# A change to a kernel

A Trainium2 kernel in Tile for eight cores. Each change is traced through the code before it is run; then its result is given, and at the end why.

## The reference

~~~python
import jax, jax.numpy as jnp
from jax import lax
import numpy as np
D_MODEL = 1024
BATCH = 1
SEQ = 512
DEPTH = 2
N_META = 16
BLOCK_Q = 128
N_HEADS_SB = 8
N_HEADS_FOX = 8
HEAD_DIM = D_MODEL // (N_HEADS_SB + N_HEADS_FOX)
D_SB = N_HEADS_SB * HEAD_DIM
D_FOX = N_HEADS_FOX * HEAD_DIM
D_IN_ATTN = 3 * D_SB + 3 * D_FOX + N_HEADS_FOX
D_FF = 2816
POOL_WINDOWS = (2, 4, 8, 16)
N_POOL_GROUPS = len(POOL_WINDOWS)
POOL_GROUP = D_MODEL // N_POOL_GROUPS
RMS_EPS = 1e-6
N_EVEN = (DEPTH + 1) // 2
N_ODD = DEPTH // 2
kernel_name = "hybrid_stickbreak_fox_pool_macaron"
def rms_norm(x, g):
    xf = x.astype(jnp.float32)
    y = xf * lax.rsqrt(jnp.mean(xf * xf, axis=-1, keepdims=True) + RMS_EPS)
    return (y * g.astype(jnp.float32)).astype(x.dtype)
def swiglu(h, w_in, w_out):
    u = h @ w_in
    gate, up = u[..., :D_FF], u[..., D_FF:]
    return (jax.nn.silu(gate) * up) @ w_out
def attn_mixer(h, w_in, b_f, w_out):
    B, L, _ = h.shape
    proj = h @ w_in
    offs = np.cumsum([0, D_SB, D_SB, D_SB, D_FOX, D_FOX, D_FOX])
    def heads(i, n):
        t = proj[..., offs[i]:offs[i + 1]]
        return t.reshape(B, L, n, HEAD_DIM).transpose(0, 2, 1, 3)
    qa, ka, va = heads(0, N_HEADS_SB), heads(1, N_HEADS_SB), heads(2, N_HEADS_SB)
    qb, kb, vb = heads(3, N_HEADS_FOX), heads(4, N_HEADS_FOX), heads(5, N_HEADS_FOX)
    f_logit = proj[..., offs[6]:]
    log_f = jax.nn.log_sigmoid(f_logit.astype(jnp.float32) + b_f.astype(jnp.float32))
    c = jnp.cumsum(log_f, axis=1).transpose(0, 2, 1)
    scale = HEAD_DIM ** -0.5
    starts = [0] + list(range(N_META, L, BLOCK_Q))
    ends = starts[1:] + [L]
    out_sb, out_fox = [], []
    for q0, q1 in zip(starts, ends):
        tpos = jnp.arange(q0, q1)[:, None]
        spos = jnp.arange(q1)[None, :]
        strict = spos < tpos
        causal = spos <= tpos
        z = jnp.einsum('bhqd,bhkd->bhqk', qa[:, :, q0:q1], ka[:, :, :q1]).astype(jnp.float32) * scale
        log_not = jnp.where(strict, jax.nn.log_sigmoid(-z), 0.0)
        rest = lax.cumsum(log_not, axis=3, reverse=True) - log_not
        a_w = jnp.where(strict, jnp.exp(jax.nn.log_sigmoid(z) + rest), 0.0)
        out_sb.append(jnp.einsum('bhqk,bhkd->bhqd', a_w.astype(va.dtype), va[:, :, :q1]))
        s = jnp.einsum('bhqd,bhkd->bhqk', qb[:, :, q0:q1], kb[:, :, :q1]).astype(jnp.float32) * scale
        s = s + c[:, :, q0:q1, None] - c[:, :, None, :q1]
        p = jax.nn.softmax(jnp.where(causal, s, -jnp.inf), axis=-1)
        out_fox.append(jnp.einsum('bhqk,bhkd->bhqd', p.astype(vb.dtype), vb[:, :, :q1]))
    o_sb = jnp.concatenate(out_sb, axis=2).transpose(0, 2, 1, 3).reshape(B, L, D_SB)
    o_fox = jnp.concatenate(out_fox, axis=2).transpose(0, 2, 1, 3).reshape(B, L, D_FOX)
    return jnp.concatenate([o_sb, o_fox], axis=-1) @ w_out
def pool_mixer(h, w_pool, scale):
    B, L, _ = h.shape
    hf = h.astype(jnp.float32).reshape(B, L, N_POOL_GROUPS, POOL_GROUP)
    cs0 = jnp.concatenate([jnp.zeros((B, 1, N_POOL_GROUPS, POOL_GROUP), jnp.float32),
                           jnp.cumsum(hf, axis=1)], axis=1)
    t = jnp.arange(L)
    pooled = []
    for g, w in enumerate(POOL_WINDOWS):
        cg = cs0[:, :, g]
        upper = cg[:, 1:]
        lower = jnp.concatenate([jnp.zeros((B, w - 1, POOL_GROUP), jnp.float32),
                                 cg[:, :L - w + 1]], axis=1)
        cnt = jnp.minimum(t + 1, w).astype(jnp.float32)[None, :, None]
        pooled.append((upper - lower) / cnt - hf[:, :, g])
    p = jnp.stack(pooled, axis=2).astype(h.dtype)
    y = jnp.einsum('blgc,gcd->blgd', p, w_pool).reshape(B, L, D_MODEL)
    return y * scale
def setup_float32(seed: int = 0) -> dict:
    key = jax.random.key(0)
    ks = jax.random.split(key, 20)
    f32 = jnp.float32
    nrm = lambda k, shp, s: jax.random.normal(k, shp, f32) * s
    return {
        "x": nrm(ks[0], (BATCH, SEQ, D_MODEL), 1.0),
        "meta_tokens": nrm(ks[1], (N_META, D_MODEL), 1.0),
        "g_ffn1": 1.0 + nrm(ks[2], (DEPTH, D_MODEL), 0.02),
        "w_ffn1_in": nrm(ks[3], (DEPTH, D_MODEL, 2 * D_FF), D_MODEL ** -0.5),
        "w_ffn1_out": nrm(ks[4], (DEPTH, D_FF, D_MODEL), D_FF ** -0.5),
        "g_mix": 1.0 + nrm(ks[5], (DEPTH, D_MODEL), 0.02),
        "g_ffn2": 1.0 + nrm(ks[6], (DEPTH, D_MODEL), 0.02),
        "w_ffn2_in": nrm(ks[7], (DEPTH, D_MODEL, 2 * D_FF), D_MODEL ** -0.5),
        "w_ffn2_out": nrm(ks[8], (DEPTH, D_FF, D_MODEL), D_FF ** -0.5),
        "w_attn_in": nrm(ks[9], (N_EVEN, D_MODEL, D_IN_ATTN), D_MODEL ** -0.5),
        "b_forget": 2.0 + nrm(ks[10], (N_EVEN, N_HEADS_FOX), 0.1),
        "w_attn_out": nrm(ks[11], (N_EVEN, D_SB + D_FOX, D_MODEL), (D_SB + D_FOX) ** -0.5),
        "w_pool": nrm(ks[12], (N_ODD, N_POOL_GROUPS, POOL_GROUP, POOL_GROUP), POOL_GROUP ** -0.5),
        "pool_scale": 1.0 + nrm(ks[13], (N_ODD, D_MODEL), 0.02),
        "g_final": 1.0 + nrm(ks[14], (D_MODEL,), 0.02),
    }
def reference_float32(x, meta_tokens, g_ffn1, w_ffn1_in, w_ffn1_out, g_mix, g_ffn2,
              w_ffn2_in, w_ffn2_out, w_attn_in, b_forget, w_attn_out,
              w_pool, pool_scale, g_final):
    B = x.shape[0]
    meta = jnp.broadcast_to(meta_tokens[None].astype(x.dtype), (B, N_META, D_MODEL))
    h = jnp.concatenate([meta, x], axis=1)
    for layer in range(DEPTH):
        h = h + 0.5 * swiglu(rms_norm(h, g_ffn1[layer]), w_ffn1_in[layer], w_ffn1_out[layer])
        u = rms_norm(h, g_mix[layer])
        i = layer // 2
        if layer % 2 == 0:
            h = h + attn_mixer(u, w_attn_in[i], b_forget[i], w_attn_out[i])
        else:
            h = h + pool_mixer(u, w_pool[i], pool_scale[i])
        h = h + 0.5 * swiglu(rms_norm(h, g_ffn2[layer]), w_ffn2_in[layer], w_ffn2_out[layer])
    return rms_norm(h, g_final)[:, N_META:]
_drawn_inputs = setup_float32
def setup_float32(seed=0):
    import zlib
    import numpy as np
    out = dict(_drawn_inputs(seed))
    spreads = {}
    factors = {'g_ffn1': 4.646,
     'g_mix': 3.177,
     'g_ffn2': 5.957,
     'b_forget': 49.592,
     'pool_scale': 18.685,
     'g_final': 8.22}
    for name, (base, spread) in spreads.items():
        noise = np.random.default_rng([zlib.crc32(name.encode()), seed]).standard_normal(out[name].shape)
        drawn = base * np.exp(spread * noise) if base else spread * noise
        out[name] = __import__('jax').numpy.asarray(drawn.astype(out[name].dtype))
    for name, factor in factors.items():
        out[name] = (out[name] * factor).astype(out[name].dtype)
    return out
def setup_inputs():
    return {k: jnp.asarray(v).astype(jnp.bfloat16) for k, v in setup_float32(0).items()}
def reference(**inputs):
    out = reference_float32(**{k: v.astype(jnp.float32) for k, v in inputs.items()})
    return jax.tree.map(lambda v: v.astype(jnp.bfloat16), out)
~~~

## The kernel

This version passes the check below. Parts that the changes do not touch are left out, as marked.

~~~python
# ... lines 1 to 3 stand in the diff
ACT = mybir.ActivationFunctionType
ALU = mybir.AluOpType
AX = mybir.AxisListType
BF = mybir.dt.bfloat16
F32 = mybir.dt.float32
TH = 264
OWN = 33
HALO = 15
EXT = OWN + HALO
FF = 352
CH = [(0, 3), (3, 6), (6, 8)]
NEG = -1.0e30
# ... lines 16 to 23 left out
class K:
# ... lines 25 to 27 left out
    def pt(self, shape, dt, name, tag=None):
        if tag is None:
            return self.ph.tile(shape, dt, name=name)
        return self.ph.tile(shape, dt, name=name, tag=tag, bufs=2)
    def phase(self, name):
        return self.tc.tile_pool(name=name, bufs=1, reuse_waits="tile")
    def sb(self, shape, dt, name, tag=None, bufs=None):
        if tag is None:
            return self.one.tile(shape, dt, name=name)
        if shape[-1] in (EXT, 8 * HALO, TH + HALO):
            return self.ph.tile(shape, dt, name=name, tag=tag, bufs=2)
        return self.rot.tile(shape, dt, name=name, tag=tag)
    def ps(self, name, dt=F32, aux=False):
        n = 512 if dt == F32 else 1024
        pool = self.psx if aux else self.psm
        return pool.tile([128, n], dt, name=name, tag="x" if aux else "m")
    def evac(self, out, in_, scale=None):
        nc = self.nc
        self.alt ^= 1
        if self.alt:
            if scale is None:
                nc.scalar.copy(out, in_)
            else:
                nc.scalar.activation(out, in_, ACT.Copy, scale=scale)
        else:
            if scale is None:
                nc.vector.tensor_copy(out, in_)
            else:
                nc.vector.tensor_scalar(out, in_, scale, None, ALU.mult)
# ... lines 57 to 68 stand in the diff
        nc.vector.memset(self.oinv[:], 1.0 / 1024.0)
        self.eps = self.sb([1, 2, EXT], BF, "eps")
        nc.vector.memset(self.eps[:, 0, :], EPS_HI)
        nc.vector.memset(self.eps[:, 1, :], EPS_LO)
        zero = self.sb([128, 128], F32, "zero")
        g = nc.gpsimd
        nc.vector.memset(self.onesf[:], 1.0)
        nc.vector.memset(zero[:], 0.0)
        nc.vector.memset(self.ones[:], 1.0)
        nc.vector.memset(self.mones[:], -1.0)
# ... lines 79 to 87 stand in the diff
        nc, ins = self.nc, self.ins
        self.vt = vt = self.sb([64, 128], BF, "vt")
        self.vnames = ["f10", "f11", "m0", "m1", "f20", "f21", "ps", "fin"]
        for i, n in enumerate(("g_ffn1", "g_mix", "g_ffn2")):
            nc.scalar.dma_start(out=vt[16 * i:16 * i + 16, :], in_=ins[n].rearrange("l (c p) -> (l c) p", p=128))
        nc.scalar.dma_start(out=vt[48:56, :], in_=ins["pool_scale"][0].rearrange("(c p) -> c p", p=128))
        nc.scalar.dma_start(out=vt[56:64, :], in_=ins["g_final"].rearrange("(c p) -> c p", p=128))
    def vectors(self):
        nc = self.nc
        pv = self.ps("pv", BF, aux=True)
        nc.tensor.transpose(pv[:, 0:64], self.vt[:], self.ident[0:64, 0:64])
        gv = self.sb([128, 64], F32, "gv")
        nc.vector.tensor_copy(gv[:], pv[:, 0:64])
        self.g = {n: gv[:, 8 * i:8 * i + 8] for i, n in enumerate(self.vnames)}
    def win_load(self, name, layer, tag, split=8):
        nc = self.nc
        w = self.wp3.tile([128, 8, 704], BF, name=tag, tag="wi")
        src = self.ins[name][layer].rearrange("(c p) (t f) -> p c t f", p=128, t=2)
        step = 8 // split
        out = []
        def piece(c):
            def go():
                nc.sync.dma_start(out=w[:, c, :].rearrange("p (t f) -> p t f", t=2), in_=src[:, c, :, bass.ds(self.pid * FF, FF)])
            return w[0:1, c, 0:1], go
        return w, [piece(c) for c in range(8)]
    def wout_load(self, name, layer, tag):
        nc = self.nc
        w = self.wp3.tile([128, 3, 1024], BF, name=tag, tag="wo")
        src = self.ins[name][layer]
        def piece(m):
            n = min(128, FF - 128 * m)
            def go():
                nc.sync.dma_start(out=w[0:n, m, :], in_=src[128 * m:128 * m + n])
            return w[0:1, m, 0:1], go
        return w, [piece(m) for m in range(3)]
    def pump(self, n=1):
        for _ in range(n):
            if self.loads:
                touch, go = self.loads.pop(0)
                self.nc.vector.memset(touch, 0.0)
                go()
    def start(self):
# ... lines 130 to 134 left out
        nc.sync.dma_start(out=e[16:32], in_=x[bass.ds(((self.pid + 7) & 7) * OWN + 17, 16)])
        nc.sync.dma_start(out=e[32:49], in_=x[bass.ds(self.pid * OWN, 17)])
        nc.sync.dma_start(out=self.own[1][:], in_=x[bass.ds(self.pid * OWN + 248, OWN)])
    def selector(self):
        nc = self.nc
        si = self.sb([49, OWN], mybir.dt.int32, "si")
        nc.gpsimd.iota(si[:], [[-1, OWN]], base=0, channel_multiplier=1)
# ... lines 142 to 144 left out
        nc.gpsimd.iota(pi[:], [[1, 8]], base=0, channel_multiplier=0)
# ... lines 146 to 148 left out
        nc.vector.tensor_copy(self.pf[:], pq[:, bass.ds(self.pidv, 1)])
        off = self.sb([128, 1], F32, "off")
# ... lines 151 to 157 left out
        self.sel = self.sb([49, OWN], BF, "sel")
# ... lines 159 to 170 left out
        for _ in range(n):
# ... lines 172 to 178 left out
        for _ in range(2):
# ... lines 180 to 194 left out
    def ffn(self, key, rhs, w, wo, ext=None, tanh=False):
        nc = self.nc
        lo = 0 if ext is None else HALO
        act = self.sb([128, 3, TH + lo], BF, f"act{key}", tag=f"act{lo}")
        if ext == 0:
            nc.gpsimd.memset(act[:, :, 0:HALO], 0.0)
        elif ext == 1:
            nc.gpsimd.tensor_copy(act[0:96, :, 0:HALO], self.act0[0:96, :, TH:TH + HALO])
            nc.gpsimd.tensor_copy(act[96:128, 0:2, 0:HALO], self.act0[96:128, 0:2, TH:TH + HALO])
        self.act0 = act
        for m in range(3):
            n = min(128, FF - 128 * m)
            gp, up = self.ps(f"g{key}{m}"), self.ps(f"u{key}{m}")
            for dst, off in ((gp, 0), (up, FF)):
                for c in range(8):
                    o = off + 128 * m
                    nc.tensor.matmul(dst[0:n, 0:TH], w[:, c, o:o + n], rhs(c), start=c == 0, stop=c == 7)
                if off == 0:
                    yield
            self.glu(key, act[:, :, lo:TH + lo], m, gp, up, tanh)
            yield
        w_ = OWN + lo
        self.P[key] = P = [self.sb([128, 8, 4, w_], BF, f"P{key}{k}", tag=f"P{k}{w_}") for k in range(2)]
        for f in range(8):
            op = self.ps(f"o{key}{f}")
            for m in range(3):
                n = min(128, FF - 128 * m)
                nc.tensor.matmul(op[:, 0:TH + lo], wo[0:n, m, 128 * f:128 * f + 128], act[0:n, m, :], start=m == 0, stop=m == 2)
            a = op[:, 0:TH + lo]
            src = bass.AP(a.tensor, a.offset, [a.ap[0], [OWN, 8], [1, w_]])
            self.evac(P[f // 4][:, :, f % 4, :], src, 0.25 if tanh else 0.5)
            if f == 3:
                self.Q[key] = [self.reduce(key + "0", P[0], w_)]
            if f == 7:
                self.Q[key].append(self.reduce(key + "1", P[1], w_))
            yield
    def reduce(self, key, P, n):
        q = self.sb([128, 4 * n], BF, f"q{key}", tag=f"q{key[-1]}{n}")
        src = P[:].rearrange("p s c j -> p s (c j)")
        with self.tc.collective(replica_groups=G8, shared_outs=[q[:]], shared_ins=[P[:]], sems=1) as cc:
            (recv,) = cc.sems
            inc = cc.remote_dma_broadcast_einops(q[:], src, remote_sem=recv, reduce="R p S f -> S p f", op=ALU.add)
            cc.wait_inc(recv, inc, acquire=[q[:]], acquire_for_writing=[P[:]])
        return q[:].rearrange("p (c j) -> p c j", j=n)
    def mean_start(self, key, n):
        nc = self.nc
        sp = self.ps(f"ssp{key}", aux=True)
        for e in range(2):
            nc.tensor.matmul(sp[:, 0:n], self.ones[0:1, :], self.eps[0:1, e, 0:n], start=e == 0, stop=False, skip_group_check=True)
        return sp
    def absorb(self, key, h, Q, g, lo):
        nc = self.nc
        n = EXT - lo
        sq = self.sb([128, 8, n], BF, f"sq{key}", tag=f"sq{n}")
        hg = self.sb([128, 8, n], F32, f"hg{key}", tag=f"hg{n}")
        for k in range(2):
            c = slice(4 * k, 4 * k + 4)
            if Q is not None:
                nc.vector.tensor_tensor(h[:, c, lo:EXT], h[:, c, lo:EXT], Q[k], ALU.add)
            nc.scalar.activation(sq[:, c], h[:, c, lo:EXT], ACT.Square)
        nc.vector.tensor_tensor(hg[:], h[:, :, lo:EXT], g.unsqueeze(2).to_broadcast([128, 8, n]), ALU.mult)
        return sq, hg
    def normed(self, key, sq, hg, out):
        nc = self.nc
        n = sq.shape[2]
        sp = self.mean_start(key, n)
        for c in range(8):
            nc.tensor.matmul(sp[:, 0:n], self.oinv[:], sq[:, c, :], start=False, stop=c == 7, skip_group_check=True)
        rs = self.rstd(key, n, sp[:, 0:n])
        nc.vector.tensor_tensor(out, hg[:], rs[:].unsqueeze(1).to_broadcast([128, 8, n]), ALU.mult)
    def norm(self, key, h, g, lo, out):
        sq, hg = self.absorb(key, h, None, g, lo)
        self.normed(key, sq, hg, out)
    def gather(self, key, mine, n, tag="hn"):
        e = self.sb([128, 8, n], BF, f"e{key}", tag=f"{tag}{n}")
        with self.tc.collective(replica_groups=G8, shared_outs=[e[:]], sems=1) as cc:
            (recv,) = cc.sems
            inc = cc.remote_dma_broadcast_einops(e[:], mine, remote_sem=recv, repeat="R p f -> S p R f")
            cc.wait_inc(recv, inc, acquire=[e[:]])
        return e
    def norm_gather(self, key, h, g, pre=None, halo=False):
        nc = self.nc
        n = 8 * OWN
        sq, hg = pre or self.absorb(key, h, None, g, HALO)
        mine = self.sb([128, n], BF, f"mine{key}", tag="mine")
        self.normed(key, sq, hg, mine[:].rearrange("p (c j) -> p c j", j=OWN))
        e = self.gather(key, mine[:], n)
        if halo:
            hm = self.sb([128, 8 * HALO], BF, f"hm{key}", tag="hm")
            nc.vector.tensor_copy(hm[:].rearrange("p (c j) -> p c j", j=HALO), h[:, :, EXT - HALO:EXT])
            self.es[key[-1]] = self.gather("h" + key, hm[:], 8 * HALO, tag="eh")
        return e[:].rearrange("p r (c j) -> p r c j", j=OWN)
    def upd(self, h, q, lo):
        self.nc.vector.tensor_tensor(h[:, :, lo:EXT], h[:, :, lo:EXT], q, ALU.add)
# ... lines 289 to 309 stand in the diff
    def attn_bias(self):
        nc = self.nc
        self.bfb = self.sb([128, 1], BF, "bfb")
# ... lines 313 to 478 stand in the diff
        with self.tc.collective(replica_groups=G8, shared_outs=[ob[:]], sems=1) as cc:
            (recv,) = cc.sems
            inc = cc.remote_dma_broadcast_einops(ob[:], self.oT[h][:].rearrange("p (s j) -> p s j", j=OWN), remote_sem=recv, rearrange="R p S f -> S p R f")
            cc.wait_inc(recv, inc, acquire=[ob[:]])
        self.ob[h] = ob
    def oproj(self, h):
        nc = self.nc
        ob = self.ob[h]
        p = self.ps(f"op{h}")
        for f in range(8):
            for r in range(8):
                nc.tensor.matmul(p[:, OWN * f:OWN * f + OWN], self.wo[:, r, 128 * f:128 * f + 128], ob[:, r, :], start=r == 0, stop=r == 7)
        self.upd(self.h[h], p[:, 0:TH].rearrange("p (c j) -> p c j", j=OWN), HALO)
# ... lines 492 to 497 left out
    def pool_setup(self):
# ... lines 499 to 501 left out
        nc.gpsimd.iota(ti[:], [[1, OWN]], base=1, channel_multiplier=0)
        nc.vector.tensor_copy(t1[:], ti[:])
        pf = self.sb([128, 1], F32, "pf33")
        nc.vector.tensor_scalar(pf[:], self.pf[:], float(OWN), None, ALU.mult)
        nc.vector.tensor_scalar(t1[:], t1[:], pf[:], None, ALU.add)
        self.rc = [self.sb([128, 8, OWN], F32, f"rc{h}") for h in range(2)]
        for g in range(4):
            w = float(2 << g)
            for k in range(2):
                nc.vector.tensor_scalar(self.rc[0][:, 2 * g + k, :], t1[:], w, None, ALU.min)
            nc.vector.memset(self.rc[1][:, 2 * g:2 * g + 2, :], 1.0 / w)
        nc.vector.reciprocal(self.rc[0][:], self.rc[0][:])
    def pool_bufs(self):
        nc = self.nc
        self.hz = self.pt([128, 2, 9, 8 * HALO], BF, "hz")
        nc.vector.memset(self.h[0][:, :, 0:HALO], 0.0)
        nc.gpsimd.memset(self.hz[:, 0, 0, :], 0.0)
    def halo_res(self, h, e):
# ... lines 520 to 524 left out
        nc.vector.tensor_copy(self.h[h][:, :, 0:HALO], z[:, h, bass.ds(self.pidv, 1), :].rearrange("p o (c j) -> p (o c) j", j=HALO))
    def pool(self, h, pre):
        nc = self.nc
        u = self.pt([128, 8, EXT], F32, f"u{h}", tag="u")
        self.normed(f"pl{h}", pre[0], pre[1], u[:])
        s2 = self.pt([128, 8, EXT], F32, f"s2{h}", tag="s2")
        s4 = self.pt([128, 6, EXT], F32, f"s4{h}", tag="s4")
        s8 = self.pt([128, 4, EXT], F32, f"s8{h}", tag="s8")
        s16 = self.pt([128, 2, EXT], F32, f"s16{h}", tag="s16")
        def add(o, i, sh):
            lo = 2 * sh - 1
            nc.vector.tensor_tensor(o[:, :, lo:EXT], i[:, :, lo:EXT], i[:, :, lo - sh:EXT - sh], ALU.add)
        add(s2, u[:], 1)
        add(s4, s2[:, 2:8], 2)
        add(s8, s4[:, 2:6], 4)
        add(s16, s8[:, 2:4], 8)
        pm = self.pt([128, 8, OWN], F32, f"pm{h}", tag="pm")
        for g, s in enumerate((s2, s4, s8, s16)):
            nc.vector.tensor_tensor(pm[:, 2 * g:2 * g + 2], s[:, 0:2, HALO:EXT], self.rc[h][:, 2 * g:2 * g + 2], ALU.mult)
        pb = self.pt([128, 8, OWN], BF, f"pb{h}", tag="pb")
        nc.vector.tensor_tensor(pb[:], pm[:], u[:, :, HALO:EXT], ALU.subtract)
        p = self.ps(f"py{h}")
        for c in range(8):
            g, mo = c // 2, c % 2
            for k in range(2):
                nc.tensor.matmul(p[:, OWN * c:OWN * c + OWN], self.wp[:, g, k, 128 * mo:128 * mo + 128], pb[:, 2 * g + k, :], start=k == 0, stop=k == 1)
        y = self.pt([128, 8, OWN], F32, f"y{h}", tag="y")
        nc.vector.tensor_tensor(y[:], p[:, 0:TH].rearrange("p (c j) -> p c j", j=OWN), self.g["ps"].unsqueeze(2).to_broadcast([128, 8, OWN]), ALU.mult)
        self.upd(self.h[h], y[:], HALO)
    def final(self, h, pre):
        nc = self.nc
        fo = self.sb([128, 8, OWN], BF, f"fo{h}")
        self.normed(f"fin{h}", pre[0], pre[1], fo[:])
        p = self.ps(f"fp{h}", BF, aux=True)
        for c in range(8):
            nc.tensor.transpose(p[0:OWN, 128 * c:128 * c + 128], fo[:, c, :], self.ident[:])
        ft = self.sb([OWN, 1024], BF, f"ft{h}")
        self.evac(ft[:], p[0:OWN, :])
        e = self.pt([OWN, 8, 1024], BF, f"fe{h}")
        with self.tc.collective(replica_groups=G8, shared_outs=[e[:]], sems=1) as cc:
            (recv,) = cc.sems
            inc = cc.remote_dma_broadcast_einops(e[:], ft[:], remote_sem=recv, repeat="R p f -> S p R f")
            cc.wait_inc(recv, inc, acquire=[e[:]])
# ... lines 568 to 573 left out
    def post(self, key, h, g, halo=False, ext=False):
        lo = 0 if ext else HALO
        pre = self.absorb(key, self.h[h], self.Q[key], self.g["m1" if ext else g], lo)
        yield
        if ext:
            self.pool(h, pre)
            yield
# ... lines 581 to 593 stand in the diff
        hn = self.hn[h]
        return lambda c: hn[:, :, c, :]
    def run(self):
        nc, tc = self.nc, self.tc
        E = mybir.EngineType
        self.pid = nc.sync.partition_id()
        self.pidv = nc.vector.partition_id()
        self.qT, self.kT, self.v, self.fl, self.nl, self.cb = {}, {}, {}, {}, {}, {}
        self.hn0, self.hn, self.es, self.P, self.Q, self.ob = {}, {}, {}, {}, {}, {}
        with tc.manual_schedule(engines={E.PE, E.SP, E.Activation, E.DVE, E.Pool}):
# ... lines 604 to 610 stand in the diff
        for _, go in p1i:
            go()
        self.load_vectors()
        self.consts()
        self.selector()
        self.attn_bias()
        self.vectors()
        w1o, p1o = self.wout_load("w_ffn1_out", 0, "w1o")
        w2i, p2i = self.win_load("w_ffn2_in", 0, "w2i")
        w2o, p2o = self.wout_load("w_ffn2_out", 0, "w2o")
        w3i, p3i = self.win_load("w_ffn1_in", 1, "w3i")
        w3o, p3o = self.wout_load("w_ffn1_out", 1, "w3o")
        self.loads = p1o + self.attn_weights() + p2i + p2o + self.attn_wo() + p3i + p3o + self.pool_w()
        self.oT = [self.sb([128, TH], BF, f"oT{h}") for h in range(2)]
        self.own_res(0)
        self.hn[0] = self.norm_gather("fa", self.h[0], self.g["f10"])
# ... lines 627 to 660 stand in the diff
            self.halo_res(1, self.es["1"])
            xa = self.post("d0", 0, "f21", ext=True)
            self.weave(self.ffn("d1", self.rhs(1), w3i, w3o, ext=1), xa, {4: 1, 5: 1, 9: 1}, NP)
            xb = self.post("d1", 1, "f21", ext=True)
            self.weave(self.ffn("e0", self.rhs(0), w4i, w4o), xb, {4: 1, 5: 1, 9: 1}, NP)
        with self.phase("ph3") as self.ph:
            step = 0
            for _ in self.ffn("e1", self.rhs(1), w4i, w4o):
                step += 1
                if step == 4:
                    pre = self.absorb("e0", self.h[0], self.Q["e0"], self.g["fin"], HALO)
                if step == 5:
                    self.final(0, pre)
            pre = self.absorb("e1", self.h[1], self.Q["e1"], self.g["fin"], HALO)
            self.final(1, pre)
# ... lines 676 to 681 left out
~~~

## The check

Each version is built for the chip and then run in the instruction-level simulator with its race detector on. The run must end, and the outputs must be finite and agree with the reference within bounds. A version can fail by a data race, a semaphore race, a deadlock, NaN or inf, wrong values, a read of memory that it has not written, or a refusal by the build. The simulator fills memory that was never written with NaN and refuses most reads of bytes that still belong to an earlier tile. Tile gives a tile its slot at its first write; tiles of one tag take their slots in the order in which the code first writes them, while other ready work may be reordered; a deadlock over slots is found when the kernel is built.

## Change 1, to the kernel above

~~~diff
--- before.py
+++ after.py
@@ -1,3 +1,4 @@
+import itertools
 from concourse import mybir
 import concourse.bass as bass
 G8 = [list(range(8))]
@@ -57,12 +58,12 @@
     def consts(self):
         nc = self.nc
         self.ident = self.sb([128, 128], BF, "ident")
-        self.identf = self.sb([128, 128], F32, "identf")
         self.ones = self.sb([128, 128], BF, "ones")
         self.onesf = self.sb([128, 128], F32, "onesf")
         self.mones = self.sb([128, 128], BF, "mones")
         self.mtri = self.sb([128, 128], BF, "mtri")
-        self.trif = self.sb([128, 128], F32, "trif")
+        self.nm_fxT = self.sb([128, 128], BF, "nm_fxT")
+        self.tb = self.sb([1, 1], F32, "tb")
         self.nm_sb = self.sb([128, 128], BF, "nm_sb")
         self.nm_fx = self.sb([128, 128], BF, "nm_fx")
         self.oinv = self.sb([128, 128], BF, "oinv")
@@ -79,9 +80,8 @@
         def sel(out, in_, fill, mult, step, op, base=0):
             g.affine_select(out[:], in_[:], [[step, 128]], op, fill, base=base, channel_multiplier=mult)
         sel(self.ident, zero, 1.0, 1, -1, ALU.not_equal)
-        sel(self.identf, zero, 1.0, 1, -1, ALU.not_equal)
         sel(self.mtri, self.mones, 0.0, 1, -1, ALU.is_ge)
-        sel(self.trif, self.onesf, 0.0, -1, 1, ALU.is_ge)
+        sel(self.nm_fxT, zero, NEG, -1, 1, ALU.is_ge)
         sel(self.nm_sb, zero, NEG, -1, 1, ALU.is_gt)
         sel(self.nm_fx, zero, NEG, 1, -1, ALU.is_ge)
     def load_vectors(self):
@@ -289,21 +289,24 @@
     def attn_weights(self):
         nc = self.nc
         src = self.ins["w_attn_in"][0].rearrange("(c p) f -> p c f", p=128)
-        self.wa = wa = self.sb([128, 8, 385], BF, "wa")
-        def piece(k, b, n, m):
+        self.wa = wa = self.sb([128, 8, 384], BF, "wa")
+        self.wf = wf = self.sb([128, 8, 64], BF, "wf")
+        self.wf1 = wf1 = self.sb([128, 8, 1], BF, "wf1")
+        def piece(k, b):
             def go():
-                nc.sync.dma_start(out=wa[:, :, k:k + n], in_=src[:, :, bass.ds(self.pid * m + b, n)])
+                nc.sync.dma_start(out=wa[:, :, k:k + 64], in_=src[:, :, bass.ds(self.pid * 64 + b, 64)])
             return wa[0:1, 0, k:k + 1], go
-        out = [piece(64 * k, b, 64, 64) for k, b in enumerate((0, 1536, 512, 2048, 1024, 2560))]
-        out.append(piece(384, 3072, 1, 1))
-        return out
+        def fgo():
+            nc.sync.dma_start(out=wf1[:], in_=src[:, :, bass.ds(self.pid + 3072, 1)])
+        nc.gpsimd.memset(wf[:], 0.0)
+        return [(wf1[0:1, 0, 0:1], fgo)] + [piece(64 * k, b) for k, b in enumerate((1536, 0, 2048, 512, 2560, 1024))]
     def attn_wo(self):
         nc = self.nc
         self.wo = wo = self.sb([128, 8, 1024], BF, "wo")
         so = self.ins["w_attn_out"][0]
         def piece(k, r):
             def go():
-                a = 512 * k + 64 * r
+                a = 512 * (1 - k) + 64 * r
                 nc.sync.dma_start(out=wo[64 * k:64 * k + 64, r:r + 2], in_=so[a:a + 128].rearrange("(r p) f -> p r f", p=64))
             return wo[64 * k:64 * k + 1, r, 0:1], go
         return [piece(k, r) for k in range(2) for r in range(0, 8, 2)]
@@ -313,166 +316,162 @@
         nc.sync.dma_start(out=self.bfb[:], in_=self.ins["b_forget"][0:1, bass.ds(self.pid, 1)].to_broadcast([128, 1]))
     def attn_setup(self):
         nc = self.nc
-        self.bf = self.sb([128, 1], F32, "bf")
-        nc.vector.tensor_copy(self.bf[:], self.bfb[:])
-        self.valid = self.sb([128, 3], F32, "valid")
-        nc.vector.memset(self.valid[:], 1.0)
-        nc.gpsimd.affine_select(self.valid[:, 2:3], self.valid[:, 2:3], [[0, 1]], ALU.is_gt, 0.0, base=66, channel_multiplier=-1)
-    def qkv(self, h, hn):
+        self.nb = self.sb([128, 1], F32, "nb")
+        nc.vector.tensor_scalar(self.nb[:], self.bfb[:], -1.0, None, ALU.mult)
+        for k in (0, 32):
+            nc.vector.tensor_copy(self.wf[:, :, k:k + 1], self.wf1[:])
+    def attn_bufs(self):
+        nc = self.nc
+        self.qb, self.kb, self.qs, self.ks, self.vf, self.vs, self.C = [], [], [], [], [], [], []
+        for h in range(2):
+            for lst, nm in ((self.qb, "qb"), (self.kb, "kb"), (self.qs, "qs"), (self.ks, "ks")):
+                lst.append(self.sb([128, TH], BF, f"{nm}{h}"))
+            self.vf.append(self.sb([128, 3, 128], BF, f"vf{h}"))
+            self.vs.append(self.sb([128, 3, 64], BF, f"vs{h}"))
+            self.C.append(self.sb([128, TH], F32, f"C{h}"))
+            g = nc.gpsimd
+            g.memset(self.qb[h][64:128], 0.0)
+            g.memset(self.qb[h][64:65], 1.0)
+            g.memset(self.qb[h][96:97], 1.0)
+            g.memset(self.vf[h][:, :, 64:128], 1.0)
+        self.vT = [self.sb([128, 297], BF, f"vT{h}") for h in range(2)]
+        for h in range(2):
+            nc.gpsimd.memset(self.vT[h][:, TH:297], 0.0)
+        self.onr = self.sb([128, TH], F32, "onr")
+        nc.gpsimd.memset(self.onr[:], 1.0)
+    def table(self, func):
+        self.nc.scalar.activation(self.tb[:], self.onesf[0:1, 0:1], func)
+    def attn(self, hq, hn):
         nc, wa = self.nc, self.wa
-        out = []
-        for k in range(2):
-            p = self.ps(f"qk{h}{k}")
+        qb, kb, qs, ks = self.qb[hq], self.kb[hq], self.qs[hq], self.ks[hq]
+        act, dve, pe = nc.scalar, nc.vector, nc.tensor
+        def proj(k):
+            p = self.ps(f"qk{hq}{k}")
             for c in range(8):
-                nc.tensor.matmul(p[:, 0:TH], wa[:, c, 128 * k:128 * k + 128], hn[:, :, c, :], start=c == 0, stop=c == 7)
-            t = self.pt([128, TH], BF, f"qkT{h}{k}")
-            self.evac(t[:], p[:, 0:TH], 0.125 if k == 0 else None)
-            out.append(t)
-        hc = self.pt([128, 8, TH], BF, f"hc{h}")
-        for lo, eng in ((0, nc.vector), (5, nc.gpsimd)):
-            hi = 5 if lo == 0 else 8
-            eng.tensor_copy(hc[:, lo:hi, :].rearrange("p c (r j) -> p c r j", j=OWN), hn[:, :, lo:hi, :].rearrange("p r c j -> p c r j"))
-        v = self.pt([128, 3, 128], BF, f"v{h}")
-        fl = self.pt([128, 3], F32, f"fl{h}")
-        nc.vector.memset(fl[:], 0.0)
+                pe.matmul(p[:, 0:TH], wa[:, c, 128 * k:128 * k + 128], hn[:, :, c, :], start=c == 0, stop=c == 7)
+            return p
+        p = proj(0)
+        act.activation(qs[64:128], p[64:128, 0:TH], ACT.Copy, scale=0.125)
+        dve.tensor_scalar(qb[0:64], p[0:64, 0:TH], 0.125, None, ALU.mult)
+        p = proj(1)
+        act.copy(ks[64:128], p[64:128, 0:TH])
+        dve.tensor_copy(kb[0:64], p[0:64, 0:TH])
+        p = self.ps(f"f{hq}", aux=True)
+        for c in range(8):
+            pe.matmul(p[64:128, 0:TH], self.wf[:, c, :], hn[:, :, c, :], start=c == 0, stop=c == 7)
+        nl = self.pt([128, TH], F32, f"nl{hq}")
+        act.activation(nl[64:128], p[64:128, 0:TH], ACT.Softplus, bias=self.nb[64:128], scale=-1.0)
+        init = self.C[0][64:128, TH - 1:TH] if hq else 0.0
+        dve.tensor_tensor_scan(self.C[hq][64:128], self.onr[64:128], nl[64:128], init, ALU.mult, ALU.add)
+        dve.tensor_copy(kb[64:128], self.C[hq][64:128])
+        dve.tensor_tensor(kb[96:128], self.C[hq][96:128], kb[96:128], ALU.subtract)
+        dg = [(hq, i, a * OWN, (b - a) * OWN) for i, (a, b) in enumerate(CH)]
+        blocks = ([(0, i, a * OWN, (b - a) * OWN) for i, (a, b) in enumerate(CH)] if hq else []) + dg
+        nch = len(blocks)
+        zd = self.ps(f"zd{hq}")
+        zs, sps = [], []
+        off = 0
+        for hk, i, s0, n in blocks:
+            if hk == hq:
+                t0, W = s0, TH - s0
+                zp = zd[:, off:off + W]
+                off += W
+            else:
+                t0, W = 0, TH
+                zp = self.ps(f"z{hq}{i}")[:, 0:TH]
+            zs.append((zp, t0, W))
+        order = list(range(nch))
+        for x in order:
+            hk, i, s0, n = blocks[x]
+            zp, t0, W = zs[x]
+            pe.matmul(zp[0:n], self.ks[hk][64:128, s0:s0 + n], qs[64:128, t0:TH], start=True, stop=False, skip_group_check=True)
+            if hk == hq:
+                pe.matmul(zp[0:n, 0:n], self.ident[0:n, 0:n], self.nm_sb[0:n, 0:n], start=False, stop=False, skip_group_check=True)
+            sp = self.pt([128, TH], BF, f"sp{hq}{x}")
+            act.activation(sp[0:n, t0:TH], zp[0:n], ACT.Softplus)
+            sps.append(sp)
+        self.table(ACT.Exp)
+        yield
+        vT = self.vT[hq]
+        p = proj(2)
+        act.copy(vT[:, 0:TH], p[:, 0:TH])
+        tp = self.ps(f"tp{hq}", BF, aux=True)
+        for i in range(3):
+            pe.transpose(tp[0:99, 128 * i:128 * i + 128], vT[:, 99 * i:99 * i + 99], self.ident[:])
+        tv = tp[0:99, 0:384].rearrange("p (i d) -> p i d", i=3)
+        dve.tensor_copy(self.vf[hq][0:99, :, 0:64], tv[:, :, 0:64])
+        act.copy(self.vs[hq][0:99], tv[:, :, 64:128])
+        yield
+        mx = self.pt([128, 2, 3], BF, f"mx{hq}")
         for i, (a, b) in enumerate(CH):
-            n = (b - a) * OWN
-            p = self.ps(f"v{h}{i}")
-            for c in range(8):
-                nc.tensor.matmul(p[0:n, 0:129], hc[:, c, a * OWN:b * OWN], wa[:, c, 256:385], start=c == 0, stop=c == 7)
-            self.evac(v[0:n, i, :], p[0:n, 0:128])
-            nc.vector.tensor_scalar(fl[0:n, i:i + 1], p[0:n, 128:129], self.bf[0:n], None, ALU.add)
-        self.qT[h], self.kT[h], self.v[h], self.fl[h] = out[0], out[1], v, fl
-    def forget_act(self, h):
-        nc = self.nc
-        nl = self.pt([128, 3], F32, f"nl{h}")
-        nc.scalar.activation(nl[:], self.fl[h][:], ACT.Softplus, scale=-1.0)
-        nc.vector.tensor_tensor(nl[:], nl[:], self.valid[:], ALU.mult)
-        self.nl[h] = nl
-    def forget(self, h):
-        nc = self.nc
-        nl = self.nl[h]
-        p = self.ps(f"fc{h}", aux=True)
-        steps = [(self.trif, nl[0:99, 0:3], 0, 3), (self.onesf, nl[0:99, 0:2], 1, 3), (self.onesf, nl[0:99, 0:1], 2, 3)]
-        if h:
-            tot = self.pt([128, 3], F32, "totA")
-            nc.vector.tensor_reduce(tot[:, 0:1], self.nl[0][:], AX.X, ALU.add)
-            nc.vector.tensor_copy(tot[:, 1:2], tot[:, 0:1])
-            nc.vector.tensor_copy(tot[:, 2:3], tot[:, 0:1])
-            steps.append((self.onesf, tot[0:99, 0:3], 0, 3))
-        for k, (l, r, a, b) in enumerate(steps):
-            nc.tensor.matmul(p[0:99, a:b], l[0:99, 0:99], r, start=k == 0, stop=k == len(steps) - 1, skip_group_check=True)
-        cc = self.pt([128, 3], F32, f"cc{h}")
-        nc.vector.tensor_copy(cc[0:99], p[0:99, 0:3])
-        pb = self.ps(f"fb{h}", aux=True)
-        for i, (a, b) in enumerate(CH):
-            n = (b - a) * OWN
-            dg = self.pt([128, 99], F32, f"dgf{h}{i}", tag="dgf")
-            nc.vector.tensor_scalar(dg[0:n, 0:n], self.identf[0:n, 0:n], cc[0:n, i:i + 1], None, ALU.mult)
-            nc.tensor.matmul(pb[0:99, a * OWN:b * OWN], self.onesf[0:n, 0:99], dg[0:n, 0:n], start=True, stop=True, skip_group_check=True)
-        cb = self.pt([128, TH], F32, f"cb{h}")
-        nc.vector.tensor_copy(cb[0:99], pb[0:99, 0:TH])
-        self.cb[h] = cb
-    def attn(self, hq, hn):
-        nc = self.nc
-        self.qkv(hq, hn)
-        yield
-        self.forget_act(hq)
-        chunks = [(hk, i, a * OWN, (b - a) * OWN) for hk in range(hq + 1) for i, (a, b) in enumerate(CH)]
-        nch = len(chunks)
-        sps = {}
-        def zmm(tag, hk, i, s0, n, last):
-            t0 = s0 if hk == hq else 0
-            p = self.ps(f"{tag}{hq}{hk}{i}")
-            W = TH - t0
-            nc.tensor.matmul(p[0:n, 0:W], self.kT[hk][0:64, s0:s0 + n], self.qT[hq][0:64, t0:TH], start=True, stop=hk != hq and last, skip_group_check=True)
-            if hk == hq:
-                nc.tensor.matmul(p[0:n, 0:n], self.ident[0:n, 0:n], self.nm_sb[0:n, 0:n], start=False, stop=last, skip_group_check=True)
-            return p, t0, W
-        for hk, i, s0, n in chunks:
-            p, t0, W = zmm("z", hk, i, s0, n, True)
-            sp = self.pt([128, TH], BF, f"sp{hq}{hk}{i}")
-            nc.scalar.activation(sp[0:n, t0:TH], p[0:n, 0:W], ACT.Softplus)
-            sps[(hk, i)] = sp
-            if i == 2:
-                yield
-        self.forget(hq)
-        pT = self.pt([128, 6, TH], BF, f"pT{hq}")
-        fx = []
-        av = []
-        def stick2(x):
-            hk, i, s0, n = chunks[x]
-            p, t0, W = zmm("y", hk, i, s0, n, False)
-            nc.tensor.matmul(p[0:n, 0:W], self.mtri[0:n, 0:n], sps[(hk, i)][0:n, t0:TH], start=False, stop=x == nch - 1, skip_group_check=True)
-            for y in range(x + 1, nch):
-                hk2, i2, s2, n2 = chunks[y]
-                u0 = s2 if hk2 == hq else 0
-                nc.tensor.matmul(p[0:n, u0 - t0:W], self.mones[0:n2, 0:n], sps[(hk2, i2)][0:n2, u0:TH], start=False, stop=y == nch - 1, skip_group_check=True)
-            a = self.pt([128, TH], BF, f"aw{hq}{hk}{i}")
-            nc.scalar.activation(a[0:n, t0:TH], p[0:n, 0:W], ACT.Exp)
-            av.append((hk, i, n, t0, a))
-        def fox1(i):
-            a, b = CH[i]
             t0, n = a * OWN, (b - a) * OWN
-            sc = self.pt([128, 2 * TH], F32, f"sc{hq}{i}", tag="sc")
-            mx = self.pt([128, 2], F32, f"mx{hq}{i}")
-            tot = 0
             for hk in range(hq + 1):
                 W = t0 + n if hk == hq else TH
-                p = self.ps(f"s{hq}{i}{hk}")
-                nc.tensor.matmul(p[0:n, 0:W], self.qT[hq][64:128, t0:t0 + n], self.kT[hk][64:128, 0:W], start=True, stop=hk != hq, skip_group_check=True)
+                p = self.ps(f"s{hq}{i}{hk}", aux=hk == hq)
+                pe.matmul(p[0:n, 0:W], qb[:, t0:t0 + n], self.kb[hk][:, 0:W], start=True, stop=hk != hq, skip_group_check=True)
                 if hk == hq:
-                    nc.tensor.matmul(p[0:n, t0:t0 + n], self.ident[0:n, 0:n], self.nm_fx[0:n, 0:n], start=False, stop=True, skip_group_check=True)
-                nc.vector.tensor_tensor(sc[0:n, TH * hk:TH * hk + W], p[0:n, 0:W], self.cb[hk][0:n, 0:W], ALU.add)
-                tot = TH * hk + W
-            nc.vector.tensor_reduce(mx[0:n, 0:1], sc[0:n, 0:tot], AX.X, ALU.max, negate=True)
-            pr = self.pt([128, 2 * TH], BF, f"pr{hq}{i}")
-            nc.scalar.activation(pr[0:n, 0:tot], sc[0:n, 0:tot], ACT.Exp, bias=mx[0:n, 0:1], accum_out=mx[0:n, 1:2])
-            fx.append((i, t0, n, mx, pr))
-        def fox2(i):
-            _, t0, n, mx, pr = fx[i]
-            nc.vector.reciprocal(mx[0:n, 0:1], mx[0:n, 1:2])
-            dg = self.pt([128, 99], BF, f"dg{hq}{i}", tag="dg")
-            nc.vector.tensor_scalar(dg[0:n, 0:n], self.ident[0:n, 0:n], mx[0:n, 0:1], None, ALU.mult)
-            for hk in range(hq + 1):
-                pp = self.ps(f"pp{hq}{i}{hk}")
-                nk = i + 1 if hk == hq else 3
-                for j in range(nk):
-                    a2, b2 = CH[j]
-                    n2 = (b2 - a2) * OWN
-                    s0 = TH * hk + a2 * OWN
-                    nc.tensor.matmul(pp[0:n2, 100 * j:100 * j + n], pr[0:n, s0:s0 + n2], dg[0:n, 0:n], start=True, stop=True, skip_group_check=True)
-                full = min(nk, 2)
-                self.evac(pT[0:99, 3 * hk:3 * hk + full, t0:t0 + n], pp[0:99, 0:100 * full].rearrange("p (k j) -> p k j", j=100)[:, :, 0:n])
-                if nk == 3:
-                    self.evac(pT[0:66, 3 * hk + 2, t0:t0 + n], pp[0:66, 200:200 + n])
-        yield
-        fox1(0)
-        stick2(0)
-        yield
-        fox1(1)
-        stick2(1)
-        yield
-        fox1(2)
-        stick2(2)
-        yield
-        for x in range(3, nch):
-            stick2(x)
-            fox2(x - 3)
-            yield
-        if nch == 3:
-            for x in range(3):
-                fox2(x)
-            yield
+                    pe.matmul(p[0:n, t0:t0 + n], self.ident[0:n, 0:n], self.nm_fx[0:n, 0:n], start=False, stop=True, skip_group_check=True)
+                dve.tensor_reduce(mx[0:n, hk, i:i + 1], p[0:n, 0:W], AX.X, ALU.max, negate=True)
+            if hq:
+                dve.tensor_tensor(mx[0:n, 0, i:i + 1], mx[0:n, 0, i:i + 1], mx[0:n, 1, i:i + 1], ALU.min)
+        yield
+        aw = []
+        for x in range(nch):
+            hk, i, s0, n = blocks[x]
+            zp, t0, W = zs[x]
+            pe.matmul(zp[0:n], self.mtri[0:n, 0:n], sps[x][0:n, t0:TH], start=False, stop=x == nch - 1, skip_group_check=True)
+            for y in range(x + 1, nch):
+                hk2, i2, s2, n2 = blocks[y]
+                u0 = s2 if hk2 == hq else 0
+                pe.matmul(zp[0:n, u0 - t0:W], self.mones[0:n2, 0:n], sps[y][0:n2, u0:TH], start=False, stop=y == nch - 1, skip_group_check=True)
+            a = self.pt([128, TH], BF, f"aw{hq}{x}")
+            act.activation(a[0:n, t0:TH], zp[0:n], ACT.Exp)
+            aw.append(a)
+            if x == 2 and hq:
+                yield
+        yield
+        p = self.ps(f"mr{hq}", aux=True)
+        for i, (a, b) in enumerate(CH):
+            t0, n = a * OWN, (b - a) * OWN
+            pe.matmul(p[0:1, t0:t0 + n], mx[0:n, 0, i:i + 1], self.ident[0:n, 0:n], start=True, stop=True, skip_group_check=True)
+        mr = self.pt([1, TH], BF, f"mr{hq}")
+        dve.tensor_copy(mr[:], p[0:1, 0:TH])
+        fp = []
+        for x in range(nch):
+            hk, i, s0, n = blocks[x]
+            t0 = s0 if hk == hq else 0
+            W = TH - t0
+            p = self.ps(f"e{hq}{x}")
+            pe.matmul(p[0:n, 0:W], self.kb[hk][:, s0:s0 + n], qb[:, t0:TH], start=True, stop=False, skip_group_check=True)
+            if hk == hq:
+                pe.matmul(p[0:n, 0:n], self.ident[0:n, 0:n], self.nm_fxT[0:n, 0:n], start=False, stop=False, skip_group_check=True)
+            pe.matmul(p[0:n, 0:W], self.ones[0:1, 0:n], mr[:, t0:TH], start=False, stop=True, skip_group_check=True)
+            a = self.pt([128, TH], BF, f"fp{hq}{x}")
+            act.activation(a[0:n, t0:TH], p[0:n, 0:W], ACT.Exp)
+            fp.append(a)
+        yield
         o = self.ps(f"osb{hq}", aux=True)
-        for x, (hk, i, n, t0, a) in enumerate(av):
-            nc.tensor.matmul(o[0:64, t0:TH], self.v[hk][0:n, i, 0:64], a[0:n, t0:TH], start=x == 0, stop=x == nch - 1, skip_group_check=True)
-        nc.scalar.copy(self.oT[hq][0:64], o[0:64, 0:TH])
+        for x in range(nch):
+            hk, i, s0, n = blocks[x]
+            t0 = s0 if hk == hq else 0
+            pe.matmul(o[64:128, t0:TH], self.vs[hk][0:n, i, :], aw[x][0:n, t0:TH], start=x == 0, stop=x == nch - 1, skip_group_check=True)
+        act.copy(self.oT[hq][64:128], o[64:128, 0:TH])
         o = self.ps(f"ofx{hq}", aux=True)
-        ch = [(hk, i, (b - a) * OWN, a * OWN if hk == hq else 0) for hk in range(hq + 1) for i, (a, b) in enumerate(CH)]
-        for x, (hk, i, n, t0) in enumerate(ch):
-            nc.tensor.matmul(o[64:128, t0:TH], self.v[hk][0:n, i, 64:128], pT[0:n, 3 * hk + i, t0:TH], start=x == 0, stop=x == nch - 1, skip_group_check=True)
-        nc.vector.tensor_copy(self.oT[hq][64:128], o[64:128, 0:TH])
+        for x in range(nch):
+            hk, i, s0, n = blocks[x]
+            t0 = s0 if hk == hq else 0
+            pe.matmul(o[:, t0:TH], self.vf[hk][0:n, i, :], fp[x][0:n, t0:TH], start=x == 0, stop=x == nch - 1, skip_group_check=True)
+        rc = self.pt([64, TH], F32, f"rcp{hq}")
+        dve.reciprocal(rc[:], o[64:128, 0:TH])
+        dve.tensor_tensor(self.oT[hq][0:64], o[0:64, 0:TH], rc[:], ALU.mult)
+        self.o_exchange(hq)
+        yield
+    def attn_out(self, h, g):
+        self.oproj(h)
+        pre = self.absorb(f"b{h}", self.h[h], None, self.g[g], HALO)
+        yield
+        self.hn[h] = self.norm_gather(f"b{h}", self.h[h], self.g[g], pre=pre)
+        yield
     def o_exchange(self, h):
         nc = self.nc
         ob = self.sb([128, 8, OWN], BF, f"ob{h}")
@@ -581,13 +580,15 @@
             pre = None
         self.hn[h] = self.norm_gather(g + key, self.h[h], self.g[g], pre=pre, halo=halo)
         yield
-    def weave(self, main, side, plan, pump={}):
+    def weave(self, main, side, plan, pump={}, do={}):
         step = 0
         for _ in main:
             step += 1
             for _ in range(plan.get(step, 0)):
                 next(side, None)
             self.pump(pump.get(step, 0))
+            if step in do:
+                do[step]()
         for _ in side:
             pass
     def rhs(self, h):
@@ -604,7 +605,7 @@
             self.body()
     def body(self):
         nc, tc = self.nc, self.tc
-        NP = {8: 1, 9: 1, 10: 1, 11: 1, 12: 1, 13: 1}
+        NP = {3: 2, 4: 2, 5: 2}
         self.h = []
         self.start()
         w1i, p1i = self.win_load("w_ffn1_in", 0, "w1i")
@@ -627,34 +628,33 @@
         self.pump(3)
         self.own_res(1)
         self.hn[1] = self.norm_gather("fb", self.h[1], self.g["f10"])
-        self.weave(self.ffn("a0", self.rhs(0), w1i, w1o), iter(()), {}, {2: 2, 3: 1, 4: 1, 5: 1, 6: 1, 7: 1, 8: 1, 9: 1, 10: 1, 11: 1, 12: 1, 13: 1})
+        self.attn_bufs()
+        self.weave(self.ffn("a0", self.rhs(0), w1i, w1o), iter(()), {}, {1: 4, 2: 3, 3: 2, 4: 2, 5: 2, 6: 2, 7: 1, 8: 1, 9: 1})
         self.attn_setup()
         xa = self.post("a0", 0, "m0")
-        self.weave(self.ffn("a1", self.rhs(1), w1i, w1o), xa, {4: 1, 5: 1}, NP)
+        self.weave(self.ffn("a1", self.rhs(1), w1i, w1o), xa, {4: 1, 5: 1}, {3: 2, 4: 2, 5: 2}, {6: lambda: self.table(ACT.Softplus)})
         w4i, p4i = self.win_load("w_ffn2_in", 1, "w4i")
         w4o, p4o = self.wout_load("w_ffn2_out", 1, "w4o")
         self.loads += p4i + p4o
         with self.phase("ph1") as self.ph:
             xb = self.post("a1", 1, "m0")
-            self.weave(self.attn(0, self.hn[0]), xb, {2: 1, 3: 1}, {3: 2, 4: 2, 5: 2})
-            self.o_exchange(0)
+            self.weave(self.attn(0, self.hn[0]), xb, {2: 1, 3: 1}, {4: 2})
             self.pool_setup()
+            self.table(ACT.Softplus)
             at = self.attn(1, self.hn[1])
+            oa = self.attn_out(0, "f20")
+            next(at)
+            next(oa)
+            next(oa)
             next(at)
             next(at)
-            self.pump(4)
-            self.oproj(0)
-            self.hn[0] = self.norm_gather("b0", self.h[0], self.g["f20"])
             next(at)
-            next(at)
-            self.weave(self.ffn("c0", self.rhs(0), w2i, w2o, tanh=True), at, {1: 1, 2: 1, 3: 1, 4: 1, 5: 1, 6: 2}, NP)
-            self.o_exchange(1)
+            side = itertools.chain(at, self.attn_out(1, "f20"))
+            self.weave(self.ffn("c0", self.rhs(0), w2i, w2o, tanh=True), side, {1: 1, 2: 1, 3: 1, 5: 1, 6: 1}, {1: 2, 2: 2, 3: 2, 4: 2})
         with self.phase("ph2") as self.ph:
             self.pool_bufs()
             xa = self.post("c0", 0, "f11", halo=True)
-            self.oproj(1)
-            self.hn[1] = self.norm_gather("b1", self.h[1], self.g["f20"])
-            self.weave(self.ffn("c1", self.rhs(1), w2i, w2o), xa, {1: 1, 2: 1}, NP)
+            self.weave(self.ffn("c1", self.rhs(1), w2i, w2o), xa, {4: 1, 5: 1}, NP)
             self.halo_res(0, self.es["0"])
             xb = self.post("c1", 1, "f11", halo=True)
             self.weave(self.ffn("d0", self.rhs(0), w3i, w3o, ext=0), xb, {4: 1, 5: 1}, NP)
~~~

### Trace

1. The hunks in order.
 - Import and consts: `identf` and `trif` go; `nm_fxT` and `tb` come.
 - `attn_weights`: `wa` narrows to 384 columns with fox before sb in each pair; `wf` and `wf1` are new. `attn_wo` swaps the row halves.
 - `attn_setup`, `attn_bufs`: `nb`, plus persistent `qb,kb,qs,ks,vf,vs,C,vT,onr` per half.
 - `attn`: rewritten. z products stay in PSUM, with all diagonal blocks in one tile `zd`. Forget sums come from a scan, fox is computed transposed, and sums come from ones columns of `vf`.
 - `attn_out`, `weave(do=)`, the pump plans and the body order change.

2. Column order. Pieces land in the order 1536, 0, 2048, 512, 2560, 1024. Projection 0 therefore has fox q on partitions 0:64 and stick-breaking q on 64:128, and k and v follow the same pattern. `a = 512 * (1 - k) + 64 * r` puts fox rows (512 on) on `wo[0:64]`. The writes are `oT[hq][0:64]` from fox and `oT[hq][64:128]` from sb. The halves agree.

3. Forget gate. Who writes `wf`? `nc.gpsimd.memset(wf[:], 0.0)` covers it, then columns 0 and 32 are copied from `wf1`. The output `p[64:128]` has the logit on rows 64 and 96 and zeros elsewhere. `nb` is -b, so Softplus with scale -1 gives softplus(-(f+b)), which is -log_f. The scan computes 1*state + nl. For half 1 it starts from `self.C[0][64:128, TH - 1:TH]`, written by attn(0). Scan inputs and scalar all start on partition 64, one quadrant, so the Trainium skill's VectorE quadrant warning is not met. `kb[64]` is the rounded C and `kb[96]` the residue. `qb` has ones on just those two rows and zeros on the other rows of 64:128, so the score gains C_s. The missing c_t is constant per query and cancels in softmax. Closed.

4. Pumps. `pump(3)` takes the three w1o pieces. The a0 plan sums to 4+3+2+2+2+2+1+1+1 = 18+... ; the sum is 4+3=7, +8=15, +3=18. That covers wf1, six wa pieces, eight w2i and three w2o. The a1 plan gives 6 of the eight wo pieces, and `{4: 2}` in attn(0) gives the last two, before `oproj(0)`. c0 and c1 then give 8+6 = 14, which covers the 11 pieces of w3i and w3o before d0. The length of `pool_w` is left out, so the later sum cannot be formed.

5. Values. `vT` has 297 columns with `vT[:, TH:297]` zeroed, and the transposes read 99*i to 99*i+99, ending at 297. `vf[0:99, :, 0:64]` and `vs[0:99]` are written, while readers use 0:n with n = 99 or 66. The ones columns of `vf` make `o[64:128]` the softmax sum in every row. The last multiply has one PSUM input and one SBUF input, which is legal.

6. Transposed fox. The maximum is negated, then `ALU.min` across halves gives minus the larger. The product with `ident` turns it into row `mr`, added through `self.ones[0:1, 0:n]`. Its bf16 rounding sits in numerator and sum alike. `nm_fxT` keeps 0 where t - s >= 0 and puts NEG elsewhere, correct for an [s, t] layout. Each `e` tile has a bank of its own and one start. Closed.

7. The tile `zd`. For hq = 0 the blocks are (s0, n) = (0, 99), (99, 99), (198, 66), with widths 264, 165, 66. The offsets are 0, 264, 429, ending at 495 of 512 fp32 columns, so everything lies in one bank. Can three groups stay open there?
 - x=0: `pe.matmul(zp[0:n], ..., start=True, stop=False, skip_group_check=True)` on columns 0:264, then the mask matmul with start=False adds NEG. Softplus reads these sums correctly.
 - x=1: again `start=True`, on columns 264:429, partitions 0:99.
 - x=2: again `start=True`, on columns 429:495, partitions 0:66.
 The Trainium skill's PSUM page states that a first_mm clears the written bits, not the data, over the whole 2 KiB bank for the quadrants it writes. x=1 writes 99 partitions, four quadrants, so every bit of block 0 becomes clear. x=2 writes 66 partitions, three quadrants, so the bits of block 1 become clear on partitions 0 to 95. The data still look right, and the softplus tiles `sp` are right.

8. The later accumulate, two yields on: `pe.matmul(zp[0:n], self.mtri[0:n, 0:n], sps[x][0:n, t0:TH], start=False, ...)`. For x=0 the bits of columns 0:264 are clear, so the matmul overwrites rather than adds. z and NEG vanish, and the column holds only minus the sum of softplus. The `mones` matmuls of y=1 and y=2 then add onto that, since the bits are set again. For x=1 the same loss happens on partitions 0 to 95. x=2 was started last and keeps its z.

9. Is the loss harmless? At a masked position of block 0, s >= t, `sp` is softplus(-1e30) = 0 for that s and each larger s, so the overwritten value is 0. `ACT.Exp` then gives weight 1 where 0 is due. Query t=0 sums about 99 values of v with weight 1 where the reference sums none. Allowed positions also lose the factor exp(z). All of it is finite. Does any other matmul restore z? The old code issued z again per block in `stick2`, in its own bank with a single start. The new code has no second z product. The loss stands on every schedule, because matmuls complete in program order.

10. For hq = 1 the blocks x=0..2 have banks of their own and are sound. Blocks 3, 4, 5 share `zd` and repeat the fault on 3 and 4. The faulty `aw` enters `osb`, `oT[64:128]`, the projection and the residual of both halves.

11. Collisions and slots. Could PE writing block 1 collide with ScalarE reading block 0? Both touch one tile, and Tile orders two engines on one bank of a tensor, so no race. In half 1, z10, z11, z12 and `zd` hold four "m" slots while `oproj`, projection 2 and the off-diagonal `s` tiles pass through the rest. Allocation comes from a free pool. The pool's `bufs` is left out, so a slot deadlock cannot be shown; with two spare slots the order proceeds.

12. Weighing. The certain fault is the repeated `start=True` in `zd` followed by `start=False` accumulation. It gives finite numbers, and the checker follows the written bits. A slot shortage, which would be met sooner at build, rests on an unseen count. The forecast is wrong values from the stick-breaking heads.

Verdict before the run: it gives wrong values (chance of passing: 6 in 100).

### Result

The version gave wrong values.

~~~text
AssertionError: relative error 9.187836e-01 > 2e-2
assert 0.9187836011550428 < 0.02
~~~

## Trying a fix

Steps 7 to 10 of the trace found this fault: repeated `start=True` in `zd` makes the later `mtri` matmuls drop z and NEG from its first two blocks. The wrong `aw` weights of both halves reach the output, consistent with 0.9187836 against 0.02. A repair must start that bank only once.

~~~diff
--- before.py
+++ after.py
@@ -385,5 +385,5 @@
             hk, i, s0, n = blocks[x]
             zp, t0, W = zs[x]
-            pe.matmul(zp[0:n], self.ks[hk][64:128, s0:s0 + n], qs[64:128, t0:TH], start=True, stop=False, skip_group_check=True)
+            pe.matmul(zp[0:n], self.ks[hk][64:128, s0:s0 + n], qs[64:128, t0:TH], start=hk != hq or i == 0, stop=False, skip_group_check=True)
             if hk == hq:
                 pe.matmul(zp[0:n, 0:n], self.ident[0:n, 0:n], self.nm_sb[0:n, 0:n], start=False, stop=False, skip_group_check=True)
~~~

The first diagonal block writes 99 partitions, so its start clears all four quadrants of the bank. The other two blocks use disjoint columns, find clear bits, overwrite once, and later additions find every bit set. Off-diagonal tiles still start their own banks. No slot, wait or width changes. The remaining risk is a numerical slip elsewhere in the rewritten attention that this error masked; the scan, transposed fox and column orders recount correctly. Chance of passing: 88 in 100.

The patched version passed the check.

The run confirms that one clearing matmul for the `zd` bank is enough for the check; the patched version was not run on a chip. The patch cures the fault and gives up nothing of the change. "A repair must start that bank only once" is too strong: a bank of its own for each diagonal block, each with its own start, would also keep the bits, at the price of more PSUM slots.

## Why change 1 failed

The Trainium skill's PSUM page decides the case: a first matmul clears the written bits, not the data, of the whole bank on the quadrants that it writes, and a later accumulate overwrites where a bit is clear. Before the change, `zmm` gave each z product a bank of its own with one start. The page reports this loss as measured on trn2, with no error raised.

The trace in hindsight. The forecast was right. Step 7 decided it, with steps 8 and 9 carrying it to the output. Two details are false. Step 1 lists `onr` among the buffers kept per half, but `attn_bufs` makes a single `onr` that both halves use. Step 8 says "two yields on"; three yields lie between the Softplus loop and the `self.mtri` matmuls: after `self.table(ACT.Exp)`, after the `vs` copy and after the `mx` loop. The conclusion does not depend on either.

Step 11 rests on a guess: "with two spare slots the order proceeds" has no printed `bufs` behind it. The result settles that doubt for the build and simulator, since the version ran to a comparison. The patched version, which differs only in one start flag, passes, so the scan, the transposed fox part, the row swap and the pump plans hold there.

To carry over. When a change packs several accumulation groups into one PSUM bank and adds to them later, list every start flag on that bank in issue order. Check, quadrant by quadrant, that no start falls there while another group of that bank and quadrant still has additions to come. If such groups must be open together, let only the first matmul issued in each quadrant clear, and give the groups disjoint columns. Groups in different quadrants, or groups finished before the next start, may each have their own start.
